# A change to a kernel

A Trainium2 kernel in Tile for eight cores. Each change is traced through the code before it is run; then its result is given, and at the end why.

## The inputs

From the reference program:

~~~python
D_MODEL = 1024
BATCH = 1
SEQ = 1024
DEPTH = 2
EPS = 1e-6
Q_BLOCK = 128
HEAD_DIM = 64
MIX_WIDTH = D_MODEL
A_V = 2 * HEAD_DIM
A_WIDTH = MIX_WIDTH // 2
A_HEADS = A_WIDTH // A_V
B_WINDOWS = (2, 4, 8, 16)
B_GROUPS = len(B_WINDOWS)
B_WIDTH = MIX_WIDTH - A_WIDTH
B_GROUP_DIM = B_WIDTH // B_GROUPS
EVEN_IN = 2 * (2 * A_HEADS * HEAD_DIM) + A_WIDTH + B_WIDTH
C_WIDTH = MIX_WIDTH // 2
CONV_W = 3
D_WIDTH = MIX_WIDTH - C_WIDTH
D_HEADS = D_WIDTH // HEAD_DIM
D_BRANCHES = ((128, 1), (512, 4), (2048, 16))
ODD_IN = 3 * C_WIDTH + 3 * D_WIDTH
D_FF = -(-8 * D_MODEL // (3 * 256)) * 256
N_EVEN = (DEPTH + 1) // 2
N_ODD = DEPTH // 2
kernel_name = "hybrid_diffattn_pool_shortconv_dilated"
_drawn_inputs = setup_float32
def setup_float32(seed: int = 0) -> dict:
    key = jax.random.key(0)
    ks = jax.random.split(key, 24)
    f32 = jnp.float32
    def nrm(k, shape, scale):
        return jax.random.normal(k, shape, f32) * scale
    return {
        "x": nrm(ks[0], (BATCH, SEQ, D_MODEL), 1.0),
        "norm_mix": 1.0 + nrm(ks[1], (DEPTH, D_MODEL), 0.05),
        "norm_ffn": 1.0 + nrm(ks[2], (DEPTH, D_MODEL), 0.05),
        "ev_w_in": nrm(ks[3], (N_EVEN, D_MODEL, EVEN_IN), D_MODEL ** -0.5),
        "ev_w_out": nrm(ks[4], (N_EVEN, MIX_WIDTH, D_MODEL), MIX_WIDTH ** -0.5),
        "ev_q_gain": 1.0 + nrm(ks[5], (N_EVEN, HEAD_DIM), 0.05),
        "ev_k_gain": 1.0 + nrm(ks[6], (N_EVEN, HEAD_DIM), 0.05),
        "ev_lambda_q1": nrm(ks[7], (N_EVEN, HEAD_DIM), 0.1),
        "ev_lambda_k1": nrm(ks[8], (N_EVEN, HEAD_DIM), 0.1),
        "ev_lambda_q2": nrm(ks[9], (N_EVEN, HEAD_DIM), 0.1),
        "ev_lambda_k2": nrm(ks[10], (N_EVEN, HEAD_DIM), 0.1),
        "ev_subln_gain": 1.0 + nrm(ks[11], (N_EVEN, A_V), 0.05),
        "ev_pool_w": nrm(ks[12], (N_EVEN, B_GROUPS, B_GROUP_DIM, B_GROUP_DIM), B_GROUP_DIM ** -0.5),
        "ev_pool_scale": 1.0 + nrm(ks[13], (N_EVEN, B_WIDTH), 0.1),
        "od_w_in": nrm(ks[14], (N_ODD, D_MODEL, ODD_IN), D_MODEL ** -0.5),
        "od_w_out": nrm(ks[15], (N_ODD, MIX_WIDTH, D_MODEL), MIX_WIDTH ** -0.5),
        "od_conv_w": nrm(ks[16], (N_ODD, CONV_W, C_WIDTH), CONV_W ** -0.5),
        "od_q_gain": 1.0 + nrm(ks[17], (N_ODD, HEAD_DIM), 0.05),
        "od_k_gain": 1.0 + nrm(ks[18], (N_ODD, HEAD_DIM), 0.05),
        "ffn_w_gate": nrm(ks[19], (DEPTH, D_MODEL, D_FF), D_MODEL ** -0.5),
        "ffn_w_up": nrm(ks[20], (DEPTH, D_MODEL, D_FF), D_MODEL ** -0.5),
        "ffn_w_down": nrm(ks[21], (DEPTH, D_FF, D_MODEL), D_FF ** -0.5),
    }
def setup_float32(seed=0):
    import zlib
    import numpy as np
    out = dict(_drawn_inputs(seed))
    spreads = {}
    factors = {'ev_lambda_k1': 170.816,
     'ev_lambda_q2': 6.904,
     'ev_lambda_k2': 8.0,
     'od_q_gain': 8.0,
     'od_k_gain': 8.0,
     'ev_lambda_q1': 64.0}
    for name, (base, spread) in spreads.items():
        noise = np.random.default_rng([zlib.crc32(name.encode()), seed]).standard_normal(out[name].shape)
        drawn = base * np.exp(spread * noise) if base else spread * noise
        out[name] = __import__('jax').numpy.asarray(drawn.astype(out[name].dtype))
    for name, factor in factors.items():
        out[name] = (out[name] * factor).astype(out[name].dtype)
    return out
def setup_inputs():
    return {k: jnp.asarray(v).astype(jnp.bfloat16) for k, v in setup_float32(0).items()}
~~~

## The kernel

This version passes the check below.

~~~python
import numpy as np
import ml_dtypes
import concourse.bass as bass
from concourse import mybir
from concourse.libnrt import (TRN2_NUM_CORES_PER_NODE, PhysicalAddress, get_dma_mask_from_physical,
                              logical_to_physical_core_id)
from concourse.kernels.custom_comms.operand import DstId, remote_transfer
BF = mybir.dt.bfloat16
F32 = mybir.dt.float32
I32 = mybir.dt.int32
ALU = mybir.AluOpType
AF = mybir.ActivationFunctionType
G8 = [list(range(8))]
EPS = 1e-6
NEG = -1e30
DFF = 2816
HALF = DFF // 2
LAG = 2
N0 = 6
def input_shard_spec():
    return {}
def _pairs(slot):
    phys = [logical_to_physical_core_id(lg, slot, trn_type="TRN2") for lg in range(TRN2_NUM_CORES_PER_NODE)]
    res = {}
    for lg, ps in enumerate(phys):
        pd = phys[lg ^ 1]
        assert pd // 8 == ps // 8
        res[ps] = (pd, get_dma_mask_from_physical(ps, pd))
    return tuple(res[p] for p in range(TRN2_NUM_CORES_PER_NODE))
def _tables():
    p = np.arange(128)[:, None].astype(np.float64)
    c = np.arange(1024)[None, :].astype(np.float64)
    dist = p + 896 - c
    b0 = np.zeros((8, 128, 1024), np.float32)
    b1 = np.zeros((8, 128, 1024), np.float32)
    w = ((dist >= 0) & (dist <= 128)).astype(np.float64)
    w += (dist >= 0) & (dist <= 512) & (dist % 4 == 0)
    w += (dist >= 0) & (dist % 16 == 0)
    for core in range(8):
        s0 = 2.0 ** (-8.0 * ((core % 4) + 1) / 4)
        s1 = 2.0 ** (-8.0 * (core + 1) / 8)
        b0[core] = np.where(dist >= 0, -s0 * dist, NEG)
        b1[core] = np.where(w > 0, np.log(np.maximum(w, 1)) - s1 * dist, NEG)
    band = np.zeros((8, 128, 3, 128), np.float32)
    k = np.arange(128)[:, None]
    q = np.arange(128)[None, :]
    for core in range(8):
        win = (2, 4, 8, 16)[core // 2]
        d = q - k
        inw = (d >= 0) & (d < win)
        band[core, :, 0] = inw / float(win) - (d == 0)
        band[core, :, 1] = inw / np.minimum(q + 1, win) - (d == 0)
        dp = q + 128 - k
        band[core, :, 2] = ((dp >= 0) & (dp < win)) / float(win)
    sh = np.zeros((128, 5, 128), np.float32)
    sh[:, 0] = q == k
    sh[:, 1] = q - k == 1
    sh[:, 2] = q - k == 2
    sh[:, 3] = q + 128 - k == 1
    sh[:, 4] = q + 128 - k == 2
    bf = ml_dtypes.bfloat16
    return (b0.reshape(1024, 1024), b1.reshape(1024, 1024), band.reshape(1024, 384).astype(bf),
            sh.reshape(128, 640).astype(bf))
def kernel(tc, ins, outs):
    nc = tc.nc
    pe, act, dve, pool_e = nc.tensor, nc.scalar, nc.vector, nc.gpsimd
    out = outs[0]
    x = ins["x"][0]
    b0_np, b1_np, band_np, sh_np = _tables()
    b0_d = nc.inline_tensor(b0_np, name="c_bias0")
    b1_d = nc.inline_tensor(b1_np, name="c_bias1")
    band_d = nc.inline_tensor(band_np, name="c_band")
    sh_d = nc.inline_tensor(sh_np, name="c_shift")
    pid = nc.sync.partition_id()
    par = pid % 2
    import contextlib
    es = contextlib.ExitStack()
    with es:
        cp = es.enter_context(tc.sbuf_pool(name="const", bufs=1))
        sp = es.enter_context(tc.sbuf_pool(name="work", bufs=2))
        wp = es.enter_context(tc.sbuf_pool(name="wts", bufs=11))
        pp = es.enter_context(tc.psum_pool(name="ps", bufs=2))
        def ps(shape, dt, tag):
            bufs = {"A": 1, "B": 2, "C": 2, "D": 1, "E": 1, "F": 1}[tag]
            return pp.tile(shape, dt, name="ps" + tag, tag=tag, bufs=bufs)
        warm = cp.tile([128, 1], F32, name="warm")
        epsc = cp.tile([128, 1], F32, name="epsc")
        dve.memset(epsc[:], EPS)
        pre = [nc.scalar.preload_act_table_set("natural_log_exp_and_others").ins]
        act.activation(warm[:], epsc[:], AF.Ln)
        vecs = cp.tile([16, 128], BF, name="vecs")
        sh = cp.tile([128, 5, 128], BF, name="sh")
        q2 = nc.scalar
        q2.dma_start(out=sh[:], in_=sh_d[:, :].rearrange("p (a b) -> p a b", a=5))
        ident = sh[:, 0]
        xall = [wp.tile([128, 4096], BF, name="wt")[:].rearrange("p (a b) -> p a b", a=4) for _ in range(2)]
        def load_x(t, q):
            q.dma_start(out=xall[t // 4][:, t % 4], in_=x[t * 128:(t + 1) * 128, :])
        load_x(0, q2)
        xown = cp.tile([128, 1024], BF, name="xown")
        W0 = cp.tile([128, 8, 320], BF, name="W0")
        w0src = ins["ev_w_in"][0].rearrange("(k p) c -> p k c", p=128)
        bias = cp.tile([128, 1024], F32, name="bias0")
        def load_bias(h):
            nc.sync.dma_start(out=bias[:, h * 512:(h + 1) * 512],
                              in_=b0_d[bass.ds(pid * 128, 128), h * 512:(h + 1) * 512])
        q2.dma_start(out=vecs[0:16, :], in_=ins["norm_mix"].rearrange("l (k p) -> (l k) p", p=128))
        qkrow = cp.tile([128, 4, 64], BF, name="qkrow")
        qkn = ["ev_q_gain", "ev_k_gain", "od_q_gain", "od_k_gain"]
        for i in range(2):
            q2.dma_start(out=qkrow[:, i], in_=ins[qkn[i]][0].partition_broadcast(128))
        nc.sync.dma_start(out=xown[:], in_=x[bass.ds(pid * 128, 128), :])
        nc.sync.dma_start(out=W0[:, :, 0:64], in_=w0src[:, :, bass.ds(pid * 64, 64)])
        nc.sync.dma_start(out=W0[:, :, 64:128], in_=w0src[:, :, bass.ds(pid * 64 + 512, 64)])
        nc.sync.dma_start(out=W0[:, :, 128:256], in_=w0src[:, :, bass.ds((pid % 4) * 128 + 1024, 128)])
        nc.sync.dma_start(out=W0[:, :, 256:320], in_=w0src[:, :, bass.ds(pid * 64 + 1536, 64)])
        band = cp.tile([128, 3, 128], BF, name="band")
        convw = cp.tile([128, 3, 64], BF, name="convw")
        pv = ps([128, 128], BF, "D")
        pe.transpose(pv[0:128, 0:16], vecs[:], ident[0:16, 0:16])
        vt = cp.tile([128, 128], F32, name="vt")
        dve.tensor_copy(vt[:, 0:16], pv[:, 0:16])
        def W0prep():
            for k in range(8):
                if k % 4 == 3:
                    act.activation(W0[:, k], W0[:, k], AF.Copy, scale=vt[:, k:k + 1])
                else:
                    dve.tensor_scalar(W0[:, k], W0[:, k], vt[:, k:k + 1], None, ALU.mult)
        gq = cp.tile([128, 2, 64], F32, name="gq")
        grow = cp.tile([128, 1024], BF, name="grow")
        lamv = cp.tile([128, 4, 64], BF, name="lamv")
        poolw = cp.tile([128, 4, 128], BF, name="poolw")
        sgain = cp.tile([128, 1], F32, name="sgain")
        nlam = cp.tile([128, 1], F32, name="nlam")
        v2 = cp.tile([32, 128], BF, name="vecs2")
        pool_e.memset(v2[:], 0.0)
        small = [
            (poolw[:], ins["ev_pool_w"][0].rearrange("g c d -> c g d")),
            (v2[0:1, :], ins["ev_subln_gain"][:, :]),
            (v2[5:21, :], ins["norm_ffn"].rearrange("l (k p) -> (l k) p", p=128)),
            (v2[1:5, :], ins["ev_pool_scale"].rearrange("o (g d) -> (o g) d", d=128)),
        ]
        for i, n in enumerate(["ev_lambda_q1", "ev_lambda_k1", "ev_lambda_q2", "ev_lambda_k2"]):
            small.append((lamv[:, i], ins[n][0].partition_broadcast(128)))
        small.append((grow[:], ins["norm_mix"][1].partition_broadcast(128)))
        def late_prep(v2):
            pv = ps([128, 128], BF, "D")
            pe.transpose(pv[:, 0:32], v2[:], ident[0:32, 0:32])
            dve.tensor_copy(vt[:, 36:68], pv[:, 0:32])
            dve.tensor_scalar(sgain[:], vt[:, 36:37], 0.8, None, ALU.mult)
            lsum = cp.tile([128, 2], F32, name="lsum")
            ltmp = cp.tile([128, 64], F32, name="ltmp")
            for i in range(2):
                dve.tensor_tensor_reduce(ltmp[:], lamv[:, 2 * i], lamv[:, 2 * i + 1], 1.0, 0.0,
                                         ALU.mult, ALU.add, lsum[:, i:i + 1])
            act.activation(lsum[:], lsum[:], AF.Exp)
            dve.scalar_tensor_tensor(nlam[:], lsum[:, 1:2], -0.2, lsum[:, 0:1], ALU.add, ALU.subtract)
        specs = []
        global_b1 = []
        limit = [16]
        gate = [None]
        def wo_spec(name, j):
            src = ins[name][0].rearrange("(k p) c -> p k c", p=128)
            return ("d", src, 4 * j, 4)
        def ffn_specs(l):
            g = ins["ffn_w_gate"][l].rearrange("(k p) c -> p k c", p=128)
            u = ins["ffn_w_up"][l].rearrange("(k p) c -> p k c", p=128)
            d = ins["ffn_w_down"][l]
            r = []
            for c in range(3):
                r.append(("g", g, c * 512, min(512, HALF - c * 512)))
                r.append(("g", u, c * 512, min(512, HALF - c * 512)))
            for j in range(3):
                r.append(("h", d, 4 * j, min(4, 11 - 4 * j)))
            return r
        specs += [wo_spec("ev_w_out", 0), wo_spec("ev_w_out", 1)]
        specs += ffn_specs(0)
        specs += [("w1",)]
        specs += [wo_spec("od_w_out", 0), wo_spec("od_w_out", 1)]
        specs += ffn_specs(1)
        NB = 11
        wt = []
        def emit_load():
            i = len(wt)
            if i >= min(len(specs), limit[0]):
                return
            s = specs[i]
            tl = wp.tile([128, 4096], BF, name="wt")
            if gate[0] is not None:
                pool_e.tensor_copy(tl[0:1, 0:1], gate[0])
            if s[0] == "g":
                _, src, c0, cn = s
                v = tl[:, 0:8 * cn].rearrange("p (k c) -> p k c", k=8)
                for k in range(0, 8, 2):
                    nc.sync.dma_start(out=v[:, k:k + 2], in_=src[:, k:k + 2, bass.ds(par * HALF + c0, cn)])
                    if small:
                        o, i_ = small.pop(0)
                        nc.sync.dma_start(out=o, in_=i_)
            elif s[0] == "h":
                _, src, k0, kn = s
                v = tl[:].rearrange("p (k c) -> p k c", k=4)
                for k in range(kn):
                    nc.sync.dma_start(out=v[:, k], in_=src[bass.ds(par * HALF + (k0 + k) * 128, 128), :])
            elif s[0] == "d":
                _, src, k0, kn = s
                v = tl[:].rearrange("p (k c) -> p k c", k=4)
                for k in range(kn):
                    nc.sync.dma_start(out=v[:, k], in_=src[:, k0 + k])
                    if small:
                        o, i_ = small.pop(0)
                        nc.sync.dma_start(out=o, in_=i_)
            else:
                v = tl[:, 0:8 * 384].rearrange("p (k c) -> p k c", k=8)
                src = ins["od_w_in"][0].rearrange("(k p) c -> p k c", p=128)
                for j, c0 in enumerate([1536, 2048, 2560, 0, 512, 1024]):
                    nc.sync.dma_start(out=v[:, :, j * 64:(j + 1) * 64], in_=src[:, :, bass.ds(pid * 64 + c0, 64)])
                for i in range(2, 4):
                    nc.sync.dma_start(out=qkrow[:, i], in_=ins[qkn[i]][0].partition_broadcast(128))
                global_b1.append(cp.tile([128, 1024], F32, name="bias1", tag="bias0"))
                nc.sync.dma_start(out=global_b1[0][:], in_=b1_d[bass.ds(pid * 128, 128), :])
                nc.sync.dma_start(
                    out=convw[:], in_=ins["od_conv_w"][0][:, bass.ds(pid * 64, 64)].partition_broadcast(128))
            wt.append(v)
        cur = [0]
        def next_w():
            i = cur[0]
            cur[0] += 1
            return wt[i]
        def first_loads():
            for t in range(1, 8):
                load_x(t, nc.sync)
                if t == 3:
                    load_bias(1)
                if t == 6:
                    load_bias(0)
            nc.sync.dma_start(out=band[:], in_=band_d[bass.ds(pid * 128, 128), :].rearrange("p (a b) -> p a b", a=3))
            for _ in range(N0):
                emit_load()
            gate[0] = None
        def rsqrt(v, n, name, bufs=2):
            y = sp.tile([128, n], F32, name=name + "_y", bufs=bufs)
            a = sp.tile([128, n], F32, name=name + "_a", bufs=bufs)
            dve.tensor_scalar(y[:].bitcast(I32), v.bitcast(I32), -0.5, float(0x5F3759DF), ALU.mult, ALU.add)
            for _ in range(2):
                dve.tensor_tensor(a[:], y[:], y[:], ALU.mult)
                dve.scalar_tensor_tensor(a[:], a[:], -0.5, v, ALU.mult, ALU.mult)
                dve.scalar_tensor_tensor(y[:], a[:], 1.5, y[:], ALU.add, ALU.mult)
            return y
        def rsqrt_a(ss, n, width, name, out=None, bias=None):
            ln = sp.tile([128, n], F32, name=name + "_l", bufs=4)
            act.activation(ln[:], ss, AF.Ln, scale=1.0 / width, bias=epsc[:] if bias is None else bias)
            if out is None:
                out = sp.tile([128, n], F32, name=name + "_r", bufs=4)[:]
            last_exp[0] = act.activation(out, ln[:], AF.Exp, scale=-0.5).ins
            return out
        sq = cp.tile([128, 1024], BF, name="sqdump")
        last_exp = [None]
        last_red = [None]
        last_in = [None]
        last_mul = [None]
        last_silu = [None]
        sq2 = cp.tile([128, 64], F32, name="sqdump2")
        def qk_prep(t, raw, gain, qkT, lo):
            s2 = sp.tile([128, 2], F32, name="s2", bufs=4)
            for i in range(2):
                w = raw[:, i * 64:(i + 1) * 64]
                dve.tensor_tensor_reduce(sq2[:], w, w, 1.0, 0.0, ALU.mult, ALU.add, s2[:, i:i + 1])
            kg = sp.tile([128, 64], F32, name="kg", bufs=3)
            pool_e.tensor_tensor(kg[:], raw[:, 64:128], gain, ALU.mult)
            r = rsqrt_a(s2[:], 2, 64, "rqk")
            nz = 3 if lo else 2
            z = sp.tile([128, 3, 2, 64], BF, name="qkz", bufs=3)
            kb = kg[:].unsqueeze(1).to_broadcast([128, 2, 64])
            act.activation(z[:, 0, 0], raw[:, 0:64], AF.Copy, scale=r[:, 0:1])
            act.activation(z[:, 1], kb, AF.Copy, scale=r[:, 1:2])
            dve.scalar_tensor_tensor(z[:, 0, 1], raw[:, 0:64], r[:, 0:1], z[:, 0, 0], ALU.mult, ALU.subtract)
            if lo:
                dve.scalar_tensor_tensor(z[:, 2], kb, r[:, 1:2], z[:, 1], ALU.mult, ALU.subtract)
            pt = ps([128, nz, 128], BF, "D")
            for i in range(nz):
                pe.transpose(pt[:, i], z[:, i].rearrange("p a b -> p (a b)"), ident)
            dve.tensor_copy(qkT[:, 0:nz, t], pt[:])
        def attend(t, qkT, nk, V, dv, bias_t, send):
            finish(t, scores(t, qkT, nk, bias_t), V, dv, send)
        def scores(t, qkT, nk, bias_t):
            n = (t + 1) * 128
            off = (7 - t) * 128
            S = sp.tile([128, 1024], F32, name="S")
            mm = sp.tile([128, 2], F32, name="mm", bufs=4)
            nh = (n + 511) // 512
            for h in range(nh):
                w = min(512, n - h * 512)
                p = ps([128, 512], F32, "B" if t == 7 else "C")
                for i in range(nk):
                    kf = qkT[:, 1 + i].rearrange("p t q -> p (t q)")
                    last_in[0] = pe.matmul(p[:, 0:w], lhsT=qkT[:, 0, t], rhs=kf[:, h * 512:h * 512 + w], start=(i == 0),
                                           stop=(i == nk - 1)).ins
                last_red[0] = dve.tensor_tensor_reduce(S[:, h * 512:h * 512 + w], p[:, 0:w], bias_t[:, off + h * 512:off + h * 512 + w],
                                         -1.0, 3e38 if h == 0 else mm[:, 0:1], ALU.add, ALU.min, mm[:, h:h + 1]).ins
            P = sp.tile([128, 1024], BF, name="P")
            den = sp.tile([128, 2], F32, name="den", bufs=4)
            ne = 2 if t == 7 else 1
            for e in range(ne):
                es_ = slice(e * n // ne, (e + 1) * n // ne)
                act.activation(P[:, es_], S[:, es_], AF.Exp, bias=mm[:, nh - 1:nh], scale=-1.0,
                               accum_out=den[:, e:e + 1])
            return P, den
        def finish(t, part, V, dv, send):
            P, den = part
            rden = sp.tile([128, 1], F32, name="rden", bufs=4)
            PT = sp.tile([128, 8, 128], BF, name="PT")
            if t < 7:
                pt = ps([128, 8, 128], BF, "E")
                for k in range(t + 1):
                    pe.transpose(pt[:, k], P[:, k * 128:(k + 1) * 128], ident)
                k1 = min(t + 1, 4)
                dve.tensor_copy(PT[:, 0:k1], pt[:, 0:k1])
                if t >= 4:
                    act.activation(PT[:, 4:t + 1], pt[:, 4:t + 1], AF.Copy)
            else:
                pts = [ps([128, 4, 128], BF, "DA"[e]) for e in range(2)]
                for k in range(8):
                    pe.transpose(pts[k // 4][:, k % 4], P[:, k * 128:(k + 1) * 128], ident)
                dve.tensor_copy(PT[:, 0:4], pts[0][:])
                dve.tensor_copy(PT[:, 4:6], pts[1][:, 0:2])
                act.activation(PT[:, 6:8], pts[1][:, 2:4], AF.Copy)
                dve.tensor_tensor(den[:, 0:1], den[:, 0:1], den[:, 1:2], ALU.add)
            dve.reciprocal(rden[:], den[:, 0:1])
            po = ps([128, dv], F32, "F")
            for k in range(t + 1):
                pe.matmul(po[:], lhsT=PT[:, k], rhs=V(k), start=(k == 0), stop=(k == t))
            last_exp[0] = act.activation(send, po[:], AF.Copy, scale=rden[:]).ins
        def send_m(dst, ss):
            n = ss.shape[1]
            if True:
                t0 = sp.tile([128, 1], F32, name="sst0")
                dve.tensor_reduce(t0[:], ss[:, 0:n - 1], mybir.AxisListType.X, ALU.add)
                dve.tensor_tensor(dst[:, 0:1], t0[:], ss[:, n - 1:n], ALU.add)
                dve.scalar_tensor_tensor(dst[:, 1:2], t0[:], ss[:, n - 1:n], dst[:, 0:1], ALU.add, ALU.subtract)
        def send_pair(cc, sem, dst, src):
            same = _pairs(0) == _pairs(1)
            for arm in tc.SwitchCoreId([mybir.EngineType.Pool],
                                       n=TRN2_NUM_CORES_PER_NODE * (1 if same else 4)):
                pd, mask = _pairs(arm.node_id_4 & 1)[arm.pa.phys]
                pa = PhysicalAddress.from_phys(pd)
                cc.remote_dma_fused([remote_transfer(
                    dst_ids=[DstId(rid=pa.rid, pnc=pa.pnc)], dma_engine_mask=mask,
                    remote_sem=sem.sem, src=src, dst=dst)])
            return bin(_pairs(0)[0][1]).count("1")
        def alltoall2(pairs):
            with tc.collective(replica_groups=G8, shared_outs=[d[:] for d, _ in pairs], sems=len(pairs)) as cc:
                incs = [cc.remote_dma_broadcast_einops(d[:], s_[:], remote_sem=sem, rearrange="R P S F -> S P R F")
                        for sem, (d, s_) in zip(cc.sems, pairs)]
                for sem, inc, (d, _) in zip(cc.sems, incs, pairs):
                    cc.wait_inc(sem, inc, acquire=[d[:]])
        def pair_swap(dst, src):
            with tc.collective(replica_groups=G8, shared_outs=[dst], sems=2) as cc:
                passed = cc.remote_sem_update_broadcast(cc.sems[1]).ins
                n = send_pair(cc, cc.sems[0], dst, src)
                cc.wait_inc(cc.sems[0], n, acquire=[dst])
                cc.wait_inc(cc.sems[1], passed.remote_sem_inc(), acquire=[dst])
        def allgather(dst, src):
            with tc.collective(replica_groups=G8, shared_outs=[dst], sems=1) as cc:
                (recv,) = cc.sems
                inc = cc.remote_dma_broadcast_einops(dst, src, remote_sem=recv, repeat="R p f -> S p R f")
                cc.wait_inc(recv, inc, acquire=[dst])
        VU = cp.tile([128, 8, 192], BF, name="VU", tag="VU")
        sO = cp.tile([128, 8, 128], BF, name="sO", tag="sO")
        sU = cp.tile([128, 8, 64], BF, name="sU", tag="sU")
        hT = cp.tile([128, 8, 1024], BF, name="hT0", tag="ag")
        ssx = cp.tile([128, 1], F32, name="ssx")
        act.activation(sq[:], xown[:], AF.Square, accum_out=ssx[:])
        def keep_warm(n, after=None):
            pw = ps([128, 512], F32, "B")
            with tc.issue_after(after) if after is not None else contextlib.nullcontext():
                for i in range(n):
                    pe.matmul(pw[:], lhsT=ident, rhs=sh[:].rearrange("p a b -> p (a b)")[:, 0:512],
                              start=True, stop=True)
        keep_warm(4)
        sums = cp.tile([128, 8, 1], F32, name="sums")
        allgather(sums[:], ssx[:])
        first_loads()
        NLOC = 3
        ssl = cp.tile([128, NLOC], F32, name="ssl")
        r8x = cp.tile([128, 8], F32, name="r8x")
        def transpose_x(t):
            px = ps([128, 8, 128], BF, "A")
            for k in range(8):
                last = pe.transpose(px[:, k], xall[t // 4][:, t % 4, k * 128:(k + 1) * 128], ident).ins
            dve.tensor_copy(hT[:, t], px[:].rearrange("p a b -> p (a b)"))
            if t < NLOC:
                act.activation(sq[:], xall[0][:, t], AF.Square, accum_out=ssl[:, t:t + 1])
                rsqrt_a(ssl[:, t:t + 1], 1, 1024, "r8", out=r8x[:, t:t + 1])
            return last
        keep_warm(6, transpose_x(0))
        W0prep()
        transpose_x(1)
        dve.scalar_tensor_tensor(gq[:, 0], qkrow[:, 0], 0.125, qkrow[:, 1], ALU.mult, ALU.mult)
        def mixer(hT, m8, W, nw, extra, gain, lo, bias_t, V, dv, send, tile_hook, mid_hook):
            if m8 is not None:
                with tc.issue_after(pre[0]):
                    r8 = rsqrt_a(m8, 8, 1024, "r8")
            else:
                r8 = r8x
            qkT = cp.tile([128, 3, 8, 128], BF, name="qkT")
            for t in range(8):
                pr = ps([128, nw], F32, "B")
                for k in range(8):
                    last_in[0] = pe.matmul(pr[:], lhsT=hT[:, t, k * 128:(k + 1) * 128], rhs=W[:, k], start=(k == 0),
                                           stop=(k == 7)).ins
                tile_hook(t, 0)
                if m8 is None and t == NLOC - 1:
                    rsqrt_a(sums[:, NLOC:, 0], 8 - NLOC, 1024, "r8", out=r8x[:, NLOC:])
                raw = sp.tile([128, 128], F32, name="raw", bufs=3)
                act.activation(raw[:], pr[:, 0:128], AF.Copy, scale=r8[:, t:t + 1])
                if t % 2 == 0:
                    dve.tensor_scalar(extra[:, t], pr[:, 128:nw], r8[:, t:t + 1], None, ALU.mult)
                else:
                    act.activation(extra[:, t], pr[:, 128:nw], AF.Copy, scale=r8[:, t:t + 1])
                qk_prep(t, raw, gain, qkT, lo)
                tile_hook(t, 1)
                if t >= LAG:
                    attend(t - LAG, qkT, 2 if lo else 1, V, dv, bias_t, send[:, t - LAG])
            for t in range(8 - LAG, 7):
                attend(t, qkT, 2 if lo else 1, V, dv, bias_t, send[:, t])
            part = scores(7, qkT, 2 if lo else 1, bias_t)
            with tc.issue_after(last_in[0]):
                last = mid_hook()
            if lo:
                keep_warm(4, last)
            finish(7, part, V, dv, send[:, 7])
        def later_rows(t, step):
            if step == 0 and t < 6:
                transpose_x(t + 2)
        def pooling():
            pu = ps([128, 8, 64], F32, "A")
            pe.matmul(pu[:, 0], lhsT=band[:, 1], rhs=VU[:, 0, 128:192], start=True, stop=True)
            pe.matmul(pu[:, 1:8], lhsT=band[:, 0], rhs=VU[:, 1:8, 128:192], start=True, stop=False)
            pe.matmul(pu[:, 1:8], lhsT=band[:, 2], rhs=VU[:, 0:7, 128:192], start=False, stop=True)
            with tc.issue_after(last_red[0]):
                dve.tensor_copy(sU[:], pu[:])
        mixer(hT, None, W0, 320, VU, gq[:, 0], False, bias, lambda k: VU[:, k, 0:128], 128, sO,
              later_rows, pooling)
        with tc.issue_after(last_exp[0]), tc.issue_after(last_red[0]):
            late_prep(v2)
        rU = cp.tile([128, 8, 64], BF, name="rU", tag="rU")
        rO = cp.tile([128, 8, 128], BF, name="rO", tag="rO")
        alltoall2([(rU, sU), (rO, sO)])
        gate[0] = rO[0:1, 7, 127:128]
        while len(wt) < NB:
            emit_load()
        gate[0] = None
        yT = cp.tile([128, 8, 128], BF, name="yT", tag="yT")
        pt = ps([128, 4, 128], BF, "D")
        for g in range(4):
            pe.transpose(pt[:, g], rU[:, 2 * g:2 * g + 2].rearrange("p r f -> p (r f)"), ident)
        uT = cp.tile([128, 4, 128], BF, name="uT")
        dve.tensor_copy(uT[:], pt[:])
        pg = ps([128, 4, 128], F32, "C")
        for g in range(4):
            pe.matmul(pg[:, g], lhsT=poolw[:, g], rhs=uT[:, g], start=True, stop=True)
        for g in range(4):
            act.activation(yT[:, 4 + g], pg[:, g], AF.Copy, scale=vt[:, 37 + g:38 + g])
        d0 = sp.tile([128, 4, 128], F32, name="d0", tag="S")
        sd = sp.tile([128, 4], F32, name="sd", bufs=1)
        sqh = sp.tile([128, 128], F32, name="sqh", bufs=1)
        for i in range(2):
            dve.scalar_tensor_tensor(d0[:, 2 * i:2 * i + 2], rO[:, 4 + 2 * i:6 + 2 * i], nlam[:], rO[:, 2 * i:2 * i + 2],
                                     ALU.mult, ALU.add)
        for h in range(2):
            act.activation(sq[:, 0:128], d0[:, h], AF.Square, accum_out=sd[:, h:h + 1])
        for h in range(2, 4):
            dve.tensor_tensor_reduce(sqh[:], d0[:, h], d0[:, h], 1.0, 0.0, ALU.mult, ALU.add, sd[:, h:h + 1])
        rd = rsqrt_a(sd[:], 4, 128, "rd")
        yn = sp.tile([128, 4, 128], BF, name="yn", tag="z", bufs=1)
        for h in range(4):
            dve.tensor_scalar(yn[:, h], d0[:, h], rd[:, h:h + 1], None, ALU.mult)
        pt = ps([128, 4, 128], BF, "D")
        for h in range(4):
            pe.transpose(pt[:, h], yn[:, h], ident)
        dve.tensor_scalar(yT[:, 0:4], pt[:], sgain[:], None, ALU.mult)
        def scaled(dst, src, gain, k):
            if k % 2:
                return dve.tensor_scalar(dst, src, gain, None, ALU.mult)
            return act.activation(dst, src, AF.Copy, scale=gain)
        def out_proj(yT, order, xres, xnew, l):
            w = [next_w(), next_w()]
            xb = sp.tile([128, 1024], BF, name="xb", bufs=1)
            hs = cp.tile([128, 1026], BF, name="ffh0")
            ss2 = sp.tile([128, 4], F32, name="ss2")
            parts = []
            for c in range(4):
                cs = slice(c * 256, (c + 1) * 256)
                p = ps([128, 256], F32, "CCFA"[c])
                for i, k in enumerate(order):
                    pe.matmul(p[:], lhsT=yT[:, k], rhs=w[k // 4][:, k % 4, cs], start=(i == 0), stop=(i == 7))
                last = dve.tensor_tensor(xb[:, cs], p[:], xres[:, cs], ALU.add).ins
                parts.append(p)
                pt = ps([128, 2, 128], BF, "D" if c % 2 == 0 else "E")
                for k in range(2 * c, 2 * c + 2):
                    ks = slice(k * 128, (k + 1) * 128)
                    pe.transpose(pt[:, k % 2], xb[:, ks], ident)
                    scaled(hs[:, ks], pt[:, k % 2], vt[:, 41 + 8 * l + k:42 + 8 * l + k], k)
            for c in range(4):
                act.activation(sq[:, 0:256], xb[:, c * 256:(c + 1) * 256], AF.Square, accum_out=ss2[:, c:c + 1])
            with tc.issue_after(last):
                for c in (3, 2, 0, 1):
                    cs = slice(c * 256, (c + 1) * 256)
                    dve.tensor_tensor(xnew[:, cs], parts[c][:], xres[:, cs], ALU.add)
            send_m(hs[:, 1024:1026], ss2)
            return hs
        def ffn(l, h0, xin, dst, prep, after):
            with tc.issue_after(last_exp[0]):
                nc.scalar.preload_act_table_set("silu_and_others")
            hs = [h0, cp.tile([128, 1026], BF, name="ffh1")]
            pair_swap(hs[1][:], hs[0][:])
            gate[0] = hs[1][0:1, 1025:1026]
            emit_load()
            emit_load()
            gate[0] = None
            aT = cp.tile([128, 2, 11, 128], BF, name="aT", tag="W0")
            w = [next_w() for _ in range(9)]
            pend = []
            nf = [0]
            def flush():
                a, R, c, n = pend.pop()
                p = ps([128, 4, 128], BF, "D" if nf[0] % 2 == 0 else "E")
                nf[0] += 1
                for j in range(n // 128):
                    pe.transpose(p[:, j], a[:, j * 128:(j + 1) * 128], ident)
                dve.tensor_copy(aT[:, R, 4 * c:4 * c + n // 128], p[:, 0:n // 128])
            def row_scale(R):
                m = sp.tile([128, 1], F32, name="fm")
                dve.tensor_tensor(m[:], hs[R][:, 1024:1025], hs[R][:, 1025:1026], ALU.add)
                dve.tensor_scalar(m[:], m[:], 1.0 / 1024, EPS, ALU.mult, ALU.add)
                return rsqrt(m[:], 1, "rf")
            for R in range(2):
                if R == 0:
                    r = row_scale(0)
                else:
                    with tc.issue_after(last_mul[0]):
                        r = row_scale(1)
                for c in range(3):
                    n = min(512, HALF - c * 512)
                    pg = ps([128, 512], F32, "B")
                    pu = ps([128, 512], F32, "A" if c % 2 == R else "F")
                    for k in range(8):
                        pe.matmul(pg[:, 0:n], lhsT=hs[R][:, k * 128:(k + 1) * 128], rhs=w[2 * c][:, k],
                                  start=(k == 0), stop=(k == 7))
                    for k in range(8):
                        pe.matmul(pu[:, 0:n], lhsT=hs[R][:, k * 128:(k + 1) * 128], rhs=w[2 * c + 1][:, k],
                                  start=(k == 0), stop=(k == 7))
                    if R == 1 and l == 0:
                        for _ in range((2, 1, 0)[c]):
                            emit_load()
                    s = sp.tile([128, 512], F32, name="silu", tag="S")
                    last_silu[0] = act.activation(s[:, 0:n], pg[:, 0:n], AF.Silu, scale=r[:]).ins
                    a = sp.tile([128, 512], BF, name="a")
                    last_mul[0] = dve.scalar_tensor_tensor(a[:, 0:n], pu[:, 0:n], r[:], s[:, 0:n], ALU.mult, ALU.mult).ins
                    if pend:
                        flush()
                    pend.append((a, R, c, n))
            flush()
            dw = w[6:]
            ysnd = cp.tile([128, 1024], F32, name="ysnd")
            yrcv = cp.tile([128, 1024], F32, name="yrcv")
            with tc.collective(replica_groups=G8, shared_outs=[yrcv[:], dst[:]], sems=8) as cc:
                incs, dsts = {}, {}
                def down(R, c):
                    p = ps([128, 256], F32, "C")
                    for k in range(11):
                        pe.matmul(p[:], lhsT=aT[:, R, k], rhs=dw[k // 4][:, k % 4, c * 256:(c + 1) * 256],
                                  start=(k == 0), stop=(k == 10))
                    return p
                def peer(c):
                    cs = slice(c * 256, (c + 1) * 256)
                    act.activation(ysnd[:, cs], down(1, c)[:], AF.Copy)
                    incs[c] = send_pair(cc, cc.sems[c], yrcv[:, cs], ysnd[:, cs])
                def own(c):
                    cs = slice(c * 256, (c + 1) * 256)
                    p = down(0, c)
                    snd = prep(c, p)
                    dsts[c] = dst[:, :, c * 256:c * 256 + snd.shape[1]]
                    incs[4 + c] = cc.remote_dma_broadcast_einops(dsts[c], snd[:], remote_sem=cc.sems[4 + c],
                                                                 repeat="R p f -> S p R f")
                def arrived(c):
                    cc.wait_inc(cc.sems[4 + c], incs[4 + c], acquire=[dsts[c]])
                    after(c, dsts[c])
                def add_peer(c):
                    cs = slice(c * 256, (c + 1) * 256)
                    cc.wait_inc(cc.sems[c], incs[c], acquire=[yrcv[:, cs]])
                    dve.tensor_tensor(xin[:, cs], xin[:, cs], yrcv[:, cs], ALU.add)
                if l == 0:
                    for c in range(4):
                        peer(c)
                    for c in range(3):
                        add_peer(c)
                    for c in range(4):
                        if c == 1:
                            add_peer(3)
                        own(c)
                        if c:
                            arrived(c - 1)
                    arrived(3)
                else:
                    for c in range(3):
                        peer(c)
                    for c in range(2):
                        add_peer(c)
                    own(0)
                    peer(3)
                    add_peer(2)
                    own(1)
                    arrived(0)
                    add_peer(3)
                    own(2)
                    arrived(1)
                    own(3)
                    arrived(2)
                    arrived(3)
        x1 = cp.tile([128, 1024], F32, name="x1", tag="xA")
        h0 = out_proj(yT, [4, 5, 6, 7, 0, 1, 2, 3], xown, x1, 0)
        x2 = cp.tile([128, 1024], F32, name="x2")
        ss4 = cp.tile([128, 4], F32, name="ss4")
        hT1 = cp.tile([128, 8, 1026], BF, name="hT1", tag="ag")
        def chunk0(c, p):
            cs = slice(c * 256, (c + 1) * 256)
            dve.tensor_tensor(x2[:, cs], p[:], x1[:, cs], ALU.add)
            xb = sp.tile([128, 256], BF, name="xb2")
            dve.tensor_tensor(xb[:], x2[:, cs], grow[:, cs], ALU.mult)
            act.activation(sq[:, 0:256], x2[:, cs], AF.Square, accum_out=ss4[:, c:c + 1])
            pt = ps([128, 2, 128], BF, "D")
            for k in range(2):
                pe.transpose(pt[:, k], xb[:, k * 128:(k + 1) * 128], ident)
            snd = sp.tile([128, 256 if c < 3 else 258], BF, name="snd%d" % c, bufs=1)
            act.activation(snd[:, 0:256], pt[:].rearrange("p a b -> p (a b)"), AF.Copy)
            if c == 3:
                send_m(snd[:, 256:258], ss4)
            return snd
        ffn(0, h0, x1, hT1, chunk0, lambda c, d: None)
        W1 = next_w()
        with tc.issue_after(last_silu[0]):
            pre[0] = nc.scalar.preload_act_table_set("natural_log_exp_and_others").ins
        limit[0] = 1000
        gate[0] = hT1[0:1, 7, 1025:1026]
        while len(wt) < len(specs):
            emit_load()
        gate[0] = None
        VC = cp.tile([128, 8, 256], BF, name="VC", tag="VU")
        sO1 = cp.tile([128, 8, 64], BF, name="sO1", tag="sO")
        sC = cp.tile([128, 8, 64], BF, name="sC", tag="sU")
        with tc.issue_after(last_mul[0]):
            dve.scalar_tensor_tensor(gq[:, 1], qkrow[:, 2], 0.125, qkrow[:, 3], ALU.mult, ALU.mult)
        z = cp.tile([128, 8, 64], BF, name="z")
        zw = cp.tile([128, 3, 8, 64], BF, name="zw")
        def gate_tile(t, step):
            if step == 0:
                return
            pool_e.tensor_tensor(z[:, t], VC[:, t, 128:192], VC[:, t, 192:256], ALU.mult)
            pool_e.tensor_tensor(zw[:, :, t], convw[:], z[:, t].unsqueeze(1).to_broadcast([128, 3, 64]), ALU.mult)
        def convolve():
            pz = ps([128, 8, 64], F32, "A")
            pe.matmul(pz[:], lhsT=sh[:, 0], rhs=zw[:, 2], start=True, stop=False)
            pe.matmul(pz[:], lhsT=sh[:, 1], rhs=zw[:, 1], start=False, stop=False)
            pe.matmul(pz[:], lhsT=sh[:, 2], rhs=zw[:, 0], start=False, stop=False)
            pe.matmul(pz[:, 1:8], lhsT=sh[:, 3], rhs=zw[:, 1, 0:7], start=False, stop=False)
            last = pe.matmul(pz[:, 1:8], lhsT=sh[:, 4], rhs=zw[:, 0, 0:7], start=False, stop=True).ins
            with tc.issue_after(last_red[0]):
                dve.tensor_tensor(sC[:], pz[:], VC[:, :, 64:128], ALU.mult)
            return last
        m8 = cp.tile([128, 8], F32, name="m8")
        dve.tensor_tensor(m8[:], hT1[:, :, 1024], hT1[:, :, 1025], ALU.add)
        mixer(hT1, m8[:], W1, 384, VC, gq[:, 1], True, global_b1[0], lambda k: VC[:, k, 0:64], 64, sO1,
              gate_tile, convolve)
        rC = cp.tile([128, 8, 64], BF, name="rC", tag="rU")
        rO1 = cp.tile([128, 8, 64], BF, name="rO1", tag="rO")
        alltoall2([(rC, sC), (rO1, sO1)])
        yT1 = cp.tile([128, 8, 128], BF, name="yT1", tag="yT")
        for i, src in enumerate([rC, rO1]):
            pt = ps([128, 4, 128], BF, "D")
            for g in range(4):
                pe.transpose(pt[:, g], src[:, 2 * g:2 * g + 2].rearrange("p r f -> p (r f)"), ident)
            dve.tensor_copy(yT1[:, 4 * i:4 * i + 4], pt[:])
        x3 = cp.tile([128, 1024], F32, name="x3", tag="xA")
        h1 = out_proj(yT1, list(range(8)), x2, x3, 1)
        every = cp.tile([128, 8, 1024], BF, name="every", tag="ag")
        def chunk1(c, p):
            cs = slice(c * 256, (c + 1) * 256)
            snd = sp.tile([128, 256], BF, name="osnd")
            dve.tensor_tensor(snd[:], p[:], x3[:, cs], ALU.add)
            return snd
        def store(c, d):
            q = nc.scalar if c % 2 else nc.sync
            q.dma_start(out=out[0].rearrange("(r p) d -> p r d", p=128)[:, :, c * 256:(c + 1) * 256], in_=d)
        ffn(1, h1, x3, every, chunk1, store)
~~~

## The check

Each version is built for the chip and then run in the instruction-level simulator with its race detector on. The run must end, and the outputs must be finite and agree with the reference within bounds. A version can fail by a data race, a semaphore race, a deadlock, NaN or inf, wrong values, a read of memory that it has not written, or a refusal by the build. The simulator fills memory that was never written with NaN and refuses most reads of bytes that still belong to an earlier tile. Tile gives a tile its slot at its first write; tiles of one tag take their slots in the order in which the code first writes them, while other ready work may be reordered; a deadlock over slots is found when the kernel is built.

## Change 1, to the kernel above

~~~diff
--- before.py
+++ after.py
@@ -27,6 +27,21 @@
         assert pd // 8 == ps // 8
         res[ps] = (pd, get_dma_mask_from_physical(ps, pd))
     return tuple(res[p] for p in range(TRN2_NUM_CORES_PER_NODE))
+def _chips(slot):
+    phys = [logical_to_physical_core_id(lg, slot, trn_type="TRN2") for lg in range(TRN2_NUM_CORES_PER_NODE)]
+    res = {}
+    for lg, ps in enumerate(phys):
+        base = lg - lg % 8
+        assert all(phys[base + d] // 8 == ps // 8 for d in range(8))
+        res[ps] = (lg % 8, tuple(phys[base + d] for d in range(8)))
+    return tuple(res[p] for p in range(TRN2_NUM_CORES_PER_NODE))
+def _common_engines(chip):
+    m = 0xFFFF
+    for a in chip:
+        for b in chip:
+            if a != b:
+                m &= get_dma_mask_from_physical(a, b)
+    return m
 def _tables():
     p = np.arange(128)[:, None].astype(np.float64)
     c = np.arange(1024)[None, :].astype(np.float64)
@@ -347,6 +362,27 @@
                     dst_ids=[DstId(rid=pa.rid, pnc=pa.pnc)], dma_engine_mask=mask,
                     remote_sem=sem.sem, src=src, dst=dst)])
             return bin(_pairs(0)[0][1]).count("1")
+        def send_root(cc, sem, buf, note):
+            same = _chips(0) == _chips(1)
+            gains = set()
+            for arm in tc.SwitchCoreId([mybir.EngineType.Pool],
+                                       n=TRN2_NUM_CORES_PER_NODE * (1 if same else 4)):
+                rank, chip = _chips(arm.node_id_4 & 1)[arm.pa.phys]
+                mask = _common_engines(chip)
+                gains.add(7 * bin(mask).count("1"))
+                ids = {}
+                for d in range(8):
+                    pa = PhysicalAddress.from_phys(chip[d])
+                    ids[d] = DstId(rid=pa.rid, pnc=pa.pnc)
+                if rank:
+                    cc.remote_dma_fused([remote_transfer(
+                        dst_ids=[ids[0]], dma_engine_mask=mask, remote_sem=sem.sem, src=buf[:, 0], dst=buf[:, rank])])
+                told = [d for d in range(1, 8) if d != rank]
+                cc.remote_dma_fused([remote_transfer(
+                    dst_ids=[ids[d] for d in told], dma_engine_mask=mask, remote_sem=sem.sem,
+                    src=buf[0:16, 0, 0:32], dsts=[note[:, rank] for d in told])])
+            assert len(gains) == 1
+            return gains.pop()
         def alltoall2(pairs):
             with tc.collective(replica_groups=G8, shared_outs=[d[:] for d, _ in pairs], sems=len(pairs)) as cc:
                 incs = [cc.remote_dma_broadcast_einops(d[:], s_[:], remote_sem=sem, rearrange="R P S F -> S P R F")
@@ -564,7 +600,8 @@
             dw = w[6:]
             ysnd = cp.tile([128, 1024], F32, name="ysnd")
             yrcv = cp.tile([128, 1024], F32, name="yrcv")
-            with tc.collective(replica_groups=G8, shared_outs=[yrcv[:], dst[:]], sems=8) as cc:
+            note = cp.tile([16, 4, 8, 32], BF, name="note")
+            with tc.collective(replica_groups=G8, shared_outs=[yrcv[:], dst[:], note[:]], sems=8) as cc:
                 incs, dsts = {}, {}
                 def down(R, c):
                     p = ps([128, 256], F32, "C")
@@ -579,6 +616,11 @@
                 def own(c):
                     cs = slice(c * 256, (c + 1) * 256)
                     p = down(0, c)
+                    if l == 1:
+                        dsts[c] = dst[:, :, cs]
+                        prep(c, p, dst[:, 0, cs])
+                        incs[4 + c] = send_root(cc, cc.sems[4 + c], dsts[c], note[:, c])
+                        return
                     snd = prep(c, p)
                     dsts[c] = dst[:, :, c * 256:c * 256 + snd.shape[1]]
                     incs[4 + c] = cc.remote_dma_broadcast_einops(dsts[c], snd[:], remote_sem=cc.sems[4 + c],
@@ -684,11 +726,8 @@
         x3 = cp.tile([128, 1024], F32, name="x3", tag="xA")
         h1 = out_proj(yT1, list(range(8)), x2, x3, 1)
         every = cp.tile([128, 8, 1024], BF, name="every", tag="ag")
-        def chunk1(c, p):
-            cs = slice(c * 256, (c + 1) * 256)
-            snd = sp.tile([128, 256], BF, name="osnd")
-            dve.tensor_tensor(snd[:], p[:], x3[:, cs], ALU.add)
-            return snd
+        def chunk1(c, p, dst):
+            dve.tensor_tensor(dst, p[:], x3[:, c * 256:(c + 1) * 256], ALU.add)
         def store(c, d):
             q = nc.scalar if c % 2 else nc.sync
             q.dma_start(out=out[0].rearrange("(r p) d -> p r d", p=128)[:, :, c * 256:(c + 1) * 256], in_=d)
~~~

### Trace

1. Hunks in order.
   - `_chips(slot)` and `_common_engines(chip)`: host tables giving a core's rank in its chip, the eight physical ids, and the engine mask common to all ordered pairs.
   - `send_root(cc, sem, buf, note)`: new remote sends from `buf[:, 0]` to slot `rank` on rank 0, plus small notes to ranks 1 to 7. Uses semaphore `sem`.
   - `note = cp.tile([16, 4, 8, 32], BF)` in const, bufs 1, tag `note`. It joins `shared_outs` in both layers; `sems=8` is unchanged.
   - `own(c)` for l == 1: `prep` writes `dst[:, 0, cs]`, `send_root` replaces the broadcast, and the increment comes from it.
   - `chunk1` writes into its third argument; the work tile `osnd` disappears.

2. Signatures. `prep(c, p, dst[:, 0, cs])` is called only when l == 1, where `prep` is `chunk1(c, p, dst)`. Layer 0 still calls `prep(c, p)` on `chunk0`. The add reads `p` [128, 256] in PSUM and `x3` in SBUF, and writes a bf16 [128, 256] slice of `every`. One PSUM tensor input is legal for VectorE, and the bf16 output is in SBUF, so PSUM's write-dtype rule does not apply. Closed.

3. Space. `note` takes 4·8·32·2 = 2048 bytes per partition. `osnd` freed 2·512 = 1024. Net growth is 1 KiB. A padded sum:
   - wts: 11·8192 = 90112.
   - const, with `ag` 16416, `qkT` 6144, `W0`/`aT` 5632 and the 4 KiB tiles: about 85300 including `note`.
   - work: about 31400.

   The total is about 206800. About 208 KiB are usable, so about 6 KiB remain. Closed.

4. Shapes of the sends. For c = 0, `dsts[0] = dst[:, :, 0:256]`, shape [128, 8, 256]. `buf[:, 0]` and `buf[:, rank]` are both [128, 256]. The note source `buf[0:16, 0, 0:32]` is [16, 32]. `note[:, 0]` is [16, 8, 32], and `[:, rank]` of it is [16, 32]. For c = 3 the columns are 768:1024, inside 1024. All match.

5. Semaphore counts. Does every core receive what the common wait expects?
   - Rank 0 receives one data send from each of ranks 1 to 7, and no note, since `told` starts at 1. That is 7 transfers.
   - Rank 1 receives a note from rank 0 (`told` is 1..7) and from ranks 2..7. That is 7.
   - Rank 4 receives notes from 0, 1, 2, 3, 5, 6, 7. That is 7.
   - Rank 7 receives notes from 0..6. That is 7.

   Each transfer uses the same common mask, so the expected gain `7 * bin(mask).count("1")` agrees with the `wait_inc` on every core, provided each engine of the mask posts one increment, as `send_pair` already assumes. `assert len(gains) == 1` checks the arms. Whether the common mask could be empty depends on a helper not printed. `cc.sems[4 + c]` is distinct for c = 0..3, and `cc.sems[0..3]` stay with the pair exchange. The counts raise no mismatch.

6. Order of source and sends. `chunk1` on VectorE writes `dst[:, 0, cs]`; `send_root` reads the same bytes by name as `src=buf[:, 0]`, a dependency for Tile. No peer writes slot 0 anywhere: data goes only to `buf[:, rank]` with `rank` nonzero, and notes go to another tile. On rank 0 the seven senders use seven slots, and each chunk uses its own columns. No two writes overlap.

7. Reuse of tag `ag`. `every` takes the slot of `hT1`. `hT1` is read by the layer-1 mixer, the `m8` add and the gate copies of `emit_load`, in code order before the all-to-all and the out projection, hence before `own(0)`. `every` stays in `shared_outs`, which covers the peers' readiness. On rank 0 this closes.

8. `note` itself. In layer 0 it is declared and no transfer names it; in layer 1 it is written remotely and never read by any instruction. Nothing reads its unwritten parts. The arrivals are covered by the count of step 5.

9. Who writes the bytes that `store` reads? `arrived(c)` ends with `after(c, dsts[c])`, and in layer 1 `after` is `store`. It issues `q.dma_start(out=out[0].rearrange(...)[:, :, c * 256:(c + 1) * 256], in_=d)` with `d = dst[:, :, cs]`, all eight slots. No branch on the core number surrounds it, so every core runs it.
   - On rank 0: slot 0 is written by `chunk1`, slots 1..7 by the peers. Complete.
   - On rank 1: slot 0 is written locally. The only data destination in `send_root` is `ids[0]`, so nothing writes slots 1..7 of `every`. The transfers that reach rank 1 land in `note`.
   - On ranks 4 and 7: the same.

   The old `repeat="R p f -> S p R f"` broadcast filled all slots on all cores; the new code does not.

10. What lies in those slots on ranks 1..7? Tag `ag` has one buffer, and its last writer there was layer 0's gather into `hT1`: 8·1026 elements per partition, which covers the 8·1024 of `every`. For c = 0 on rank 1, slot 1 columns 0:256 are elements 1024..1279 of the row. As `hT1` these are its slot 0 statistics columns 1024..1025 and then the start of its slot 1. They belong to the earlier tile.

11. Could the acquire make the read valid? `wait_inc(..., acquire=[dsts[c]])` names the region and orders the store after the count, but it writes no bytes. Rank 1's count is met by notes, which carry no such data. The simulator refuses most reads of bytes that still belong to an earlier tile, and these still do. If only rank 0's output were compared, the other cores' store DMAs would still perform that read. The printed lines do not show which cores' outputs are compared; were the read let through, the stale finite `hT1` values would be wrong output on ranks 1..7.

12. Remaining place: the l == 1 schedule still calls `own(0)`, `peer(3)`, `add_peer(2)`, `own(1)`, `arrived(0)` and so on. Each `arrived(c)` follows its `own(c)`, and no core needs a result of another core's store. No cycle is visible.

13. Weighing. Counts, shapes, space and ordering close. The stores on ranks 1..7 read seven of eight slots of `every`, which nothing on those cores writes; this holds on every schedule, first met at `arrived(0)` of layer 1. The forecast is a refused read of another tile's data, with wrong values as the weaker alternative. A pass would need the simulator to count the acquire as a write and only rank 0 to be compared.

Verdict before the run: it reads memory that it has not written, or goes out of bounds (chance of passing: 16 in 100).

### Result

The version read memory that it had not written, or went out of bounds.

~~~text
concourse.bass_interp.WorkerFailure: Worker process crashed during simulation: 2 (exit code 1), 4 (exit code 1), 7 (exit code 1), 8 (exit code 1)
Worker 2 raised RuntimeError: Attempt to read data for sbuf tensor every_2633 (id: 326) accessed memory that's potentially conflicting with
- hT1_942 (line 667, id: 167)
(The other workers' errors are in this exception's `raised`, and on stderr.)
~~~

## Trying a fix

Steps 9 to 11 found this fault. Worker 2 read `every_2633` (id 326) while its bytes still conflicted with `hT1_942` (id 167): `store` reads eight slots, though `send_root` sends data only to `ids[0]`. Only rank 0 may store, so the guard belongs in `store`.

~~~diff
--- before.py
+++ after.py
@@ -730,5 +730,9 @@
             dve.tensor_tensor(dst, p[:], x3[:, c * 256:(c + 1) * 256], ALU.add)
         def store(c, d):
-            q = nc.scalar if c % 2 else nc.sync
-            q.dma_start(out=out[0].rearrange("(r p) d -> p r d", p=128)[:, :, c * 256:(c + 1) * 256], in_=d)
+            same = _chips(0) == _chips(1)
+            for arm in tc.SwitchCoreId([mybir.EngineType.Pool],
+                                       n=TRN2_NUM_CORES_PER_NODE * (1 if same else 4)):
+                if _chips(arm.node_id_4 & 1)[arm.pa.phys][0] == 0:
+                    pool_e.dma_start(out=out[0].rearrange("(r p) d -> p r d", p=128)[:, :, c * 256:(c + 1) * 256],
+                                     in_=d)
         ffn(1, h1, x3, every, chunk1, store)
~~~

Only the arms of rank 0 read all eight slots, after the seven data sends that the count covers, so the refused read is gone. No space or count changes. The risks are arms with no instruction, a Pool queue that waits between sends, and a check that also compares the outputs of ranks 1 to 7, which now stay unwritten. Each chunk's sends precede its store, so no cycle is expected; the comparison weighs most. Chance of passing: 62 in 100.

The patched version passed the check.

The pass confirms that a store confined to rank 0's Pool arms meets no refused read, and that ranks 1 to 7 need no written output for this check; nothing was run on a chip. The patch cures the fault. It gives up the stores on ranks 1 to 7 and the alternation of `nc.scalar` and `nc.sync`, and puts rank 0's stores on the queue of its later sends. "Only rank 0 may store" is too strong: the other ranks hold slot 0, their own rows, and could store those.

## Why change 1 failed

The rule comes from the stated check: most reads of bytes that still belong to an earlier tile are refused, as this store's was. An `acquire=` orders a read after a count and supplies no bytes, so each core that reads a slot needs a write into its own copy of that slot, by the core itself or by a peer's send. Before the change the `repeat="R p f -> S p R f"` broadcast filled all eight slots on every core.

On a chip (not run), by the code the unguarded store would copy leftover bytes of the earlier tile into the outputs of ranks 1 to 7, while rank 0 receives its seven slots and stores the right rows.

The trace in hindsight. Step 9 decided it, finding slots 1 to 7 unwritten on the non-root ranks; steps 10 and 11 turned that into the refused read. Recounted, these hold: 7 arrivals per core, 2048 bytes for `note` against 1024 freed for `osnd`, and `every` elements 1024 to 1279 over two statistics columns of `hT1` and then its slot 1.

Steps 5 and 11 left two doubts to unprinted lines: the engine mask and which cores' outputs are compared. The pass of the patched version settles that the counts are met in the simulator. It also implies that the outputs of ranks 1 to 7 are not compared, since the patched version writes none there. The alternative of step 11, wrong values, was not reached.

To carry over. When a broadcast to all cores becomes a send to one root, check every read that still runs on the other cores: each byte must be written in that core's own memory, locally or by a peer, and a completion count with `acquire=` orders the read but supplies none.
